# A change to a kernel

A Trainium2 kernel in Tile. Each change is traced through the code before it is run; then its result is given, and at the end why.

## The inputs

From the reference program:

~~~python
D_MODEL = 4096
BATCH = 1
SEQ = 256
DEPTH = 1
D_MIX = D_MODEL
D_GLA = D_MIX // 2
D_S5 = D_MIX - D_GLA
GLA_HEADS = 4
GLA_DK_TOTAL = D_GLA // 2
GLA_DK = GLA_DK_TOTAL // GLA_HEADS
GLA_DV = D_GLA // GLA_HEADS
GLA_GATE_RANK = 16
GLA_GATE_TAU = 16.0
GLA_CHUNK = 64
S5_GROUP = 16
S5_GROUPS = D_S5 // S5_GROUP
S5_STATE = 64
S5_DT_MIN = 1e-3
S5_DT_MAX = 1e-1
DEEPNORM_ALPHA = (2.0 * DEPTH) ** 0.25
DEEPNORM_BETA = (8.0 * DEPTH) ** -0.25
NORM_EPS = 1e-5
SPLIT_IDX = (
    GLA_DK_TOTAL,
    2 * GLA_DK_TOTAL,
    2 * GLA_DK_TOTAL + D_GLA,
    2 * GLA_DK_TOTAL + D_GLA + GLA_GATE_RANK,
    2 * GLA_DK_TOTAL + 2 * D_GLA + GLA_GATE_RANK,
    2 * GLA_DK_TOTAL + 2 * D_GLA + GLA_GATE_RANK + D_S5,
)
D_IN = 2 * GLA_DK_TOTAL + 2 * D_GLA + GLA_GATE_RANK + 2 * D_S5
kernel_name = 'hymba_gla_s5_deepnorm_adaln'
_first_inputs = setup_inputs
_narrow_inputs = setup_inputs
~~~

The reference program's inputs, by name, type and shape:

~~~text
x: float32 [1, 256, 4096]
c: float32 [1, 4096]
w_ada: float32 [1, 4096, 12288]
b_ada: float32 [1, 12288]
w_in: float32 [1, 4096, 10256]
w_gla_gate: float32 [1, 16, 1024]
b_gla_gate: float32 [1, 1024]
gla_norm_g: float32 [1, 512]
s5_lambda_re: float32 [1, 128, 64]
s5_lambda_im: float32 [1, 128, 64]
s5_log_dt: float32 [1, 128]
s5_b_re: float32 [1, 128, 64, 16]
s5_b_im: float32 [1, 128, 64, 16]
s5_c_re: float32 [1, 128, 16, 64]
s5_c_im: float32 [1, 128, 16, 64]
s5_d: float32 [1, 2048]
w_glu: float32 [1, 2048, 2048]
b_glu: float32 [1, 2048]
w_out: float32 [1, 4096, 4096]
ln_g: float32 [1, 4096]
ln_b: float32 [1, 4096]
~~~

## The kernel

This version passes the check below.

~~~python
import math
from contextlib import ExitStack, contextmanager
import numpy as np
import concourse.bass as bass
import concourse.tile as tile
from concourse import mybir
from concourse._compat import with_exitstack
F32 = mybir.dt.float32
F32R = mybir.dt.float32r
I32 = mybir.dt.int32
U32 = mybir.dt.uint32
AF = mybir.ActivationFunctionType
ALU = mybir.AluOpType
PSUM = bass.MemoryType.PSUM
P = 128
D = 4096
SEQ = 256
NH = 4
CH = 64
NCH = SEQ // CH
TAU = 16.0
DK_SCALE = 256 ** -0.5
DV = 512
EPS = 1e-5
ALPHA = 2.0 ** 0.25
NPAIR = 64
NB = 4
SPS, RAWS, HIS, LOS, T0 = 20, 6, 3, 3, 5
LATE, BG_LATE = 60, 100
ADA_LEAD = 1
RATES = (1.3, 0.85)
GATE_RATES = (1.2, 0.2, 0.7, 0.6, 0.6)
PAIRED = (6, 7, 7, 7, 7, 8, 7)
KINDS = (
    [("zs", i) for i in range(4)]
    + [("u", i) for i in range(4)]
    + [("qk", 0), ("va", 0), ("vb", 0), ("zg", 0)]
    + [c for h in range(1, 4) for c in (("qk", h), ("v", h), ("zg", h))]
)
WIDTHS = {"va": 256, "vb": 272}
FIRST_V = KINDS.index(("vb", 0))
S5_AT = KINDS.index(("qk", 0))
TAGS = {"rows": ("gr", 1), "x": ("s2", 4), "ta": ("s2", 4), "w1": ("s2", 4), "lam": ("s2", 4), "bc": ("s1", 2), "sc1": ("s0", 2), "sc2": ("s0", 2)}
COL0 = {"v": 2048, "zg": 4112, "u": 6160, "zs": 8208}
class Emit:
    def __init__(self, tc, ctx, io):
        self.tc, self.nc, self.io = tc, tc.nc, io
        pool = lambda name, bufs, **k: ctx.enter_context(tc.tile_pool(name=name, bufs=bufs, **k))
        self.cp = pool("cp", 1)
        self.sp = pool("sp", SPS)
        self.bp = pool("bp", 1)
        self.rp = pool("rp", RAWS)
        self.wp = pool("wp", HIS)
        self.tp = pool("tp", 1)
        self.dp = pool("dp", 1, space=bass.MemoryType.DRAM)
        self.mm = pool("mm", 2, space=PSUM)
        self.px = pool("px", 2, space=PSUM)
        self.pz = pool("pz", 2, space=PSUM)
        self.n = 0
    def nm(self, s):
        self.n += 1
        return f"{s}_{self.n}"
    def slot(self, shape, dt=F32, name="s"):
        return self.sp.tile(shape, dt, tag="s4", name=self.nm(name))
    def raw(self, shape, src):
        t = self.rp.tile(shape, F32, tag="raw", name=self.nm("raw"))
        self.nc.sync.dma_start(out=t, in_=src)
        return t
    def banks(self):
        return self.mm.tile([P, 2, 512], F32, tag="mm", name=self.nm("mm"))
    def xbank(self, shape=(P, 512)):
        return self.px.tile(list(shape), F32, tag="px", name=self.nm("px"))
    def zbank(self, shape=(P, 512)):
        return self.pz.tile(list(shape), F32, tag="pz", name=self.nm("pz"))
    def tmp(self, shape, tag):
        n = int(np.prod(shape[1:]))
        slot, bufs = TAGS.get(tag) or (("g2", 4) if n > 64 else ("t0", T0))
        return self.tp.tile(list(shape), F32, tag=slot, name=self.nm(tag), bufs=bufs)
    @contextmanager
    def later(self, n):
        self.tc.cur_priority = self.tc.cur_priority + n
        yield
        self.tc.cur_priority = self.tc.cur_priority - n
    def split(self, src):
        nc = self.nc
        hi = self.wp.tile(list(src.shape), F32R, tag="hi", name=self.nm("hi"))
        lo = self.wp.tile(list(src.shape), F32R, tag="lo", name=self.nm("lo"), bufs=LOS)
        nc.scalar.copy(out=hi, in_=src)
        nc.vector.tensor_tensor(out=lo, in0=src, in1=hi.bitcast(F32), op=ALU.subtract)
        return hi, lo
    def consts(self):
        nc, cp, io = self.nc, self.cp, self.io
        def load(name, shape, src):
            t = cp.tile(shape, F32, name=name)
            nc.sync.dma_start(out=t, in_=src)
            return t
        self.ct = load("ct", [P, 32], io["c_col"])
        self.silu_c = cp.tile([P, 32], F32, name="silu_c")
        nc.scalar.activation(out=self.silu_c, in_=self.ct, func=AF.Silu)
        self.ones = cp.tile([P, 1], F32, name="ones")
        nc.vector.memset(self.ones, 1.0)
        self.bada = load("bada", [P, 2, 32], io["b_ada_ss"])
        self.bglu = load("bglu", [P, 16], io["b_glu"])
        self.bgate = load("bgate", [P, 8], io["b_gla_gate"])
        self.ident = load("ident", [P, P], io["ident"])
        self.eye4 = load("eye4", [P, 32], io["eye4"])
        self.causal = load("causal", [P, P], io["causal"])
        self.smask = load("smask", [P, SEQ], io["smask"])
        self.dcol = load("dcol", [32, 64], io["s5_d"])
        self.gg = load("gg", [P, DV // P], io["gla_norm_g"])
    def ada_sums(self, piece):
        nc = self.nc
        self.rows = rows = self.tmp([P, 1024], "rows")
        for kt in range(32):
            t = self.raw([P, 1024], self.io["ada"][piece, kt])
            c = self.silu_c[:, kt : kt + 1]
            if kt == 0:
                nc.vector.tensor_scalar(out=rows, in0=t, scalar1=c, scalar2=None, op0=ALU.mult)
            else:
                nc.vector.scalar_tensor_tensor(out=rows, in0=t, scalar=c, in1=rows, op0=ALU.mult, op1=ALU.add)
            yield
    def ada_steps(self, unit):
        nc, io = self.nc, self.io
        xs = [self.tmp([P, 2, SEQ], "x") for _ in range(2)]
        for i in range(2):
            nc.gpsimd.dma_start(out=xs[i], in_=io["xT"][:, unit * 4 + 2 * i : unit * 4 + 2 * i + 2, :])
        yield from self.ada_sums(unit)
        ps = self.xbank([P, 2, 4, 64])[:, :, :, 0]
        for s in range(2):
            for kt in range(4):
                nc.tensor.matmul(ps[:, s, kt : kt + 1], lhsT=self.rows[:, 512 * s + kt * P : 512 * s + kt * P + P],
                                 rhs=self.ones[:, 0:1], start=True, stop=True)
        m1 = self.tmp([P, 2, 4], "m1")
        nc.vector.tensor_tensor(out=m1, in0=ps, in1=self.bada[:, :, unit * 4 : unit * 4 + 4], op=ALU.add)
        nc.vector.tensor_scalar(out=m1[:, 1], in0=m1[:, 1], scalar1=1.0, scalar2=None, op0=ALU.add)
        hi = self.slot([P, 4, SEQ], F32R, "hhi")
        lo = self.slot([P, 4, SEQ], F32R, "hlo")
        for kt in range(4):
            x = xs[kt // 2][:, kt % 2]
            nc.scalar.activation(out=x, in_=x, func=AF.Identity, scale=m1[:, 1, kt : kt + 1], bias=m1[:, 0, kt : kt + 1])
            nc.scalar.copy(out=hi[:, kt], in_=x)
            nc.vector.tensor_tensor(out=lo[:, kt], in0=x, in1=hi[:, kt].bitcast(F32), op=ALU.subtract)
        self.h[unit] = (hi, lo)
        yield
    def alloc_acc(self):
        acc = lambda name, n: [self.slot([P, 2, 512], name=name) for _ in range(n)]
        zsu = self.bp.tile([P, 8, 2, 512], F32, tag="b32", name="zsu")
        self.acc = {"qk": acc("qk", NH), "v": acc("v", NH), "zg": acc("zg", NH),
                    "zs": [zsu[:, i] for i in range(4)], "u": [zsu[:, 4 + i] for i in range(4)]}
        self.glr = self.cp.tile([P, 2, 16], F32, name="glr")
        self.glrt = self.cp.tile([16, SEQ], F32, name="glrt")
        self.zsd = self.dp.tile([P, 16, SEQ], F32, tag="zsd", name="zsd")
    def win_chunk(self, idx, units, first, last):
        nc, io = self.nc, self.io
        kind, i = KINDS[idx]
        w = WIDTHS.get(kind, 512)
        ps = self.banks()
        for n, unit in enumerate(units):
            hhi, hlo = self.h[unit]
            for half in range(2):
                src = io[f"w_{kind}"][2 * unit + half] if kind in WIDTHS else io["w_in"][idx - 2 * (idx > FIRST_V), 2 * unit + half]
                whi, wlo = self.split(self.raw([P, 2, w], src))
                todo = [(m, kt, t, r) for ts in (((hhi, whi), (hlo, whi)), ((hhi, wlo),)) for m in range(2) for kt in range(2) for t, r in ts]
                begun, left = set(), [t[0] for t in todo]
                for m, kt, t, r in todo:
                    left.remove(m)
                    st = n + half == 0 and m not in begun
                    en = n == len(units) - 1 and half == 1 and m not in left
                    begun.add(m)
                    nc.tensor.matmul(ps[:, m, 0:w], lhsT=t[:, 2 * half + kt, m * P : m * P + P], rhs=r[:, kt], start=st, stop=en)
        if kind == "va":
            parts = [(self.acc["v"][0][:, :, 0:256], ps[:, :, 0:256])]
        elif kind == "vb":
            parts = [(self.acc["v"][0][:, :, 256:512], ps[:, :, 0:256]), (self.glr, ps[:, :, 256:272])]
        else:
            parts = [(self.acc[kind][i], ps)]
        for d, p in parts:
            if first:
                nc.scalar.copy(out=d, in_=p)
            else:
                nc.vector.tensor_tensor(out=d, in0=p, in1=d, op=ALU.add)
        if not last:
            return
        dst = parts[0][0]
        if kind == "zg":
            nc.scalar.activation(out=dst, in_=dst, func=AF.Silu)
        if kind == "zs":
            for half in range(2):
                st = self.tmp([P, 2, SEQ], "zst")
                nc.scalar.activation(out=st, in_=self.turned(dst, 2 * half), func=AF.Silu)
                nc.gpsimd.dma_start(out=self.zsd[:, 4 * i + 2 * half : 4 * i + 2 * half + 2], in_=st)
        if kind == "u":
            self.s5_u4(i)
        if kind == "vb":
            tp = self.xbank()[0:16, 0:SEQ]
            for m in range(2):
                nc.tensor.transpose(out=tp[:, m * P : m * P + P], in_=self.glr[:, m], identity=self.ident)
            nc.scalar.copy(out=self.glrt, in_=tp)
    def turned(self, src, t0):
        tp = self.xbank([P, 2, SEQ])
        for t in range(2):
            for m in range(2):
                self.nc.tensor.transpose(out=tp[:, t, m * P : m * P + P], in_=src[:, m, (t0 + t) * P : (t0 + t + 1) * P], identity=self.ident)
        return tp
    def exp_exact(self, out, x, t):
        v = self.nc.vector
        C = 12582912.0
        xc, n, r, p, b = t
        v.tensor_scalar(out=xc, in0=x, scalar1=-170.0, scalar2=170.0, op0=ALU.max, op1=ALU.min)
        v.tensor_scalar(out=n, in0=xc, scalar1=math.log2(math.e), scalar2=C, op0=ALU.mult, op1=ALU.add)
        v.tensor_scalar(out=n, in0=n, scalar1=-C, scalar2=None, op0=ALU.add)
        v.scalar_tensor_tensor(out=r, in0=n, scalar=-0.693359375, in1=xc, op0=ALU.mult, op1=ALU.add)
        v.scalar_tensor_tensor(out=r, in0=n, scalar=2.12194440e-4, in1=r, op0=ALU.mult, op1=ALU.add)
        v.tensor_scalar(out=p, in0=r, scalar1=1.0 / 5040, scalar2=None, op0=ALU.mult)
        for k in (720, 120, 24, 6, 2, 1):
            v.scalar_tensor_tensor(out=p, in0=p, scalar=1.0 / k, in1=r, op0=ALU.add, op1=ALU.mult)
        v.tensor_scalar(out=p, in0=p, scalar1=1.0, scalar2=None, op0=ALU.add)
        for _ in range(2):
            v.tensor_scalar(out=xc, in0=n, scalar1=-126.0, scalar2=127.0, op0=ALU.max, op1=ALU.min)
            v.tensor_tensor(out=n, in0=n, in1=xc, op=ALU.subtract)
            v.tensor_scalar(out=xc, in0=xc, scalar1=127.0, scalar2=8388608.0, op0=ALU.add, op1=ALU.mult)
            v.tensor_copy(out=b, in_=xc)
            v.tensor_tensor(out=p, in0=p, in1=b.bitcast(F32), op=ALU.mult)
        v.tensor_copy(out=out, in_=p)
    def sincos(self, sin, cos, z, t):
        v = self.nc.vector
        C = 12582912.0
        k, r, r2, s, c, m, a, b = t
        v.tensor_scalar(out=k, in0=z, scalar1=2.0 / math.pi, scalar2=C, op0=ALU.mult, op1=ALU.add)
        v.tensor_scalar(out=k, in0=k, scalar1=-C, scalar2=None, op0=ALU.add)
        v.scalar_tensor_tensor(out=r, in0=k, scalar=-1.5703125, in1=z, op0=ALU.mult, op1=ALU.add)
        v.scalar_tensor_tensor(out=r, in0=k, scalar=-4.837512969970703125e-4, in1=r, op0=ALU.mult, op1=ALU.add)
        v.scalar_tensor_tensor(out=r, in0=k, scalar=-7.54978995489188216e-8, in1=r, op0=ALU.mult, op1=ALU.add)
        v.tensor_tensor(out=r2, in0=r, in1=r, op=ALU.mult)
        v.tensor_scalar(out=s, in0=r2, scalar1=-1.9515295891e-4, scalar2=8.3321608736e-3, op0=ALU.mult, op1=ALU.add)
        v.tensor_tensor(out=s, in0=s, in1=r2, op=ALU.mult)
        v.scalar_tensor_tensor(out=s, in0=s, scalar=-1.6666654611e-1, in1=r2, op0=ALU.add, op1=ALU.mult)
        v.tensor_tensor(out=s, in0=s, in1=r, op=ALU.mult)
        v.tensor_tensor(out=s, in0=s, in1=r, op=ALU.add)
        v.tensor_scalar(out=c, in0=r2, scalar1=2.443315711809948e-5, scalar2=-1.388731625493765e-3, op0=ALU.mult, op1=ALU.add)
        v.tensor_tensor(out=c, in0=c, in1=r2, op=ALU.mult)
        v.scalar_tensor_tensor(out=c, in0=c, scalar=4.166664568298827e-2, in1=r2, op0=ALU.add, op1=ALU.mult)
        v.scalar_tensor_tensor(out=c, in0=c, scalar=-0.5, in1=r2, op0=ALU.add, op1=ALU.mult)
        v.tensor_scalar(out=c, in0=c, scalar1=1.0, scalar2=None, op0=ALU.add)
        v.tensor_scalar(out=m, in0=k, scalar1=0.25, scalar2=C, op0=ALU.mult, op1=ALU.add)
        v.tensor_scalar(out=m, in0=m, scalar1=-C, scalar2=None, op0=ALU.add)
        v.scalar_tensor_tensor(out=m, in0=m, scalar=-4.0, in1=k, op0=ALU.mult, op1=ALU.add)
        v.tensor_tensor(out=a, in0=m, in1=m, op=ALU.mult)
        v.tensor_scalar(out=a, in0=a, scalar1=1.0, scalar2=None, op0=ALU.is_equal)
        v.tensor_scalar(out=b, in0=a, scalar1=-1.0, scalar2=1.0, op0=ALU.mult, op1=ALU.add)
        v.tensor_tensor(out=r, in0=a, in1=c, op=ALU.mult)
        v.tensor_tensor(out=r2, in0=b, in1=s, op=ALU.mult)
        v.tensor_tensor(out=r, in0=r, in1=r2, op=ALU.add)
        v.tensor_scalar(out=k, in0=m, scalar1=-0.5, scalar2=None, op0=ALU.is_lt)
        v.scalar_tensor_tensor(out=k, in0=m, scalar=1.5, in1=k, op0=ALU.is_gt, op1=ALU.add)
        v.tensor_scalar(out=k, in0=k, scalar1=-2.0, scalar2=1.0, op0=ALU.mult, op1=ALU.add)
        v.tensor_tensor(out=sin, in0=r, in1=k, op=ALU.mult)
        v.tensor_tensor(out=r, in0=a, in1=s, op=ALU.mult)
        v.tensor_tensor(out=r2, in0=b, in1=c, op=ALU.mult)
        v.tensor_tensor(out=r, in0=r, in1=r2, op=ALU.add)
        v.tensor_scalar(out=k, in0=m, scalar1=0.5, scalar2=None, op0=ALU.is_gt)
        v.scalar_tensor_tensor(out=k, in0=m, scalar=-1.5, in1=k, op0=ALU.is_lt, op1=ALU.add)
        v.tensor_scalar(out=k, in0=k, scalar1=-2.0, scalar2=1.0, op0=ALU.mult, op1=ALU.add)
        v.tensor_tensor(out=cos, in0=r, in1=k, op=ALU.mult)
    def cmul(self, out, a, b, t):
        v = self.nc.vector
        v.tensor_tensor(out=t, in0=a[:, 0:1].broadcast_to([P, 2, 64]), in1=b, op=ALU.mult)
        v.tensor_tensor(out=out, in0=a[:, 1:2].broadcast_to([P, 2, 64]), in1=b[:, ::-1], op=ALU.mult)
        v.tensor_tensor(out=out[:, 0], in0=t[:, 0], in1=out[:, 0], op=ALU.subtract)
        v.tensor_tensor(out=out[:, 1], in0=t[:, 1], in1=out[:, 1], op=ALU.add)
    def s5_params(self):
        nc, cp = self.nc, self.cp
        v = nc.vector
        lam = self.tmp([P, 3, 64], "lam")
        nc.gpsimd.dma_start(out=lam, in_=self.io["s5_lam"])
        sc = self.slot([P, 13, 64], name="s5scratch")
        ib = sc[:, 12].bitcast(I32)
        lr, li, ld = lam[:, 0], lam[:, 1], lam[:, 2]
        s = [sc[:, i] for i in range(12)]
        dt, zr, zi, mag = s[0], s[1], s[2], s[3]
        self.exp_exact(dt, ld, (s[4], s[5], s[6], s[7], ib))
        v.tensor_tensor(out=zr, in0=lr, in1=dt, op=ALU.mult)
        v.tensor_tensor(out=zi, in0=li, in1=dt, op=ALU.mult)
        self.exp_exact(mag, zr, (s[4], s[5], s[6], s[7], ib))
        self.pw = cp.tile([P, 3, 4, 64], F32, name="pw")
        self.af = cp.tile([P, 3, 4, 64], F32, name="af")
        self.a4 = cp.tile([P, 2, 2, 64], F32, name="a4")
        pw, af, a4 = self.pw, self.af, self.a4
        sn, cs = s[0], s[1]
        self.sincos(sn, cs, zi, s[4:12])
        a = sc[:, 10:12]
        v.tensor_tensor(out=a[:, 0], in0=mag, in1=cs, op=ALU.mult)
        v.tensor_tensor(out=a[:, 1], in0=mag, in1=sn, op=ALU.mult)
        den, nr, t, w = s[2], s[3], s[4], s[5]
        ni = a[:, 1]
        v.tensor_tensor(out=den, in0=lr, in1=lr, op=ALU.mult)
        v.tensor_tensor(out=t, in0=li, in1=li, op=ALU.mult)
        v.tensor_tensor(out=den, in0=den, in1=t, op=ALU.add)
        v.reciprocal(out=den, in_=den)
        v.tensor_scalar(out=nr, in0=a[:, 0], scalar1=-1.0, scalar2=None, op0=ALU.add)
        f = af[:, 0:2, 0]
        v.tensor_tensor(out=t, in0=nr, in1=lr, op=ALU.mult)
        v.tensor_tensor(out=w, in0=ni, in1=li, op=ALU.mult)
        v.tensor_tensor(out=t, in0=t, in1=w, op=ALU.add)
        v.tensor_tensor(out=f[:, 0], in0=t, in1=den, op=ALU.mult)
        v.tensor_tensor(out=t, in0=ni, in1=lr, op=ALU.mult)
        v.tensor_tensor(out=w, in0=nr, in1=li, op=ALU.mult)
        v.tensor_tensor(out=t, in0=t, in1=w, op=ALU.subtract)
        v.tensor_tensor(out=f[:, 1], in0=t, in1=den, op=ALU.mult)
        t2 = sc[:, 6:8]
        for k in range(1, 4):
            self.cmul(af[:, 0:2, k], a, af[:, 0:2, k - 1], t2)
        v.tensor_copy(out=pw[:, 1:3, 3], in_=a)
        for k in range(2, -1, -1):
            self.cmul(pw[:, 1:3, k], a, pw[:, 1:3, k + 1], t2)
        for o, i in ((pw[:, 0], pw[:, 2]), (af[:, 1], af[:, 1]), (af[:, 2], af[:, 0])):
            v.tensor_scalar(out=o, in0=i, scalar1=-1.0, scalar2=None, op0=ALU.mult)
        p4 = pw[:, 1:3, 0]
        for i in range(2):
            v.tensor_copy(out=a4[:, 0, i], in_=p4[:, 0])
        v.tensor_scalar(out=a4[:, 1, 0], in0=p4[:, 1], scalar1=-1.0, scalar2=None, op0=ALU.mult)
        v.tensor_copy(out=a4[:, 1, 1], in_=p4[:, 1])
        self.pad = [cp.tile([P, NB, 2, 4, 2, 16], F32, name=f"pad{i}") for i in range(2)]
        self.w0 = [cp.tile([P, NB, P], F32, name=f"w0_{i}") for i in range(2)]
        for t in self.pad + self.w0:
            nc.gpsimd.memset(t, 0.0)
    def pad_products(self, pad, src, co, m, on_act=False):
        nc = self.nc
        sh = [P, NB, 8, 16]
        ts = []
        for part, m in enumerate((m, 1 - m)):
            t = self.tmp(sh, "ta")
            c = co[:, m : m + 2].rearrange("p r k n -> p n (r k)").unsqueeze(3).broadcast_to(sh)
            nc.vector.tensor_tensor(out=t, in0=src[:, :, part, :].unsqueeze(2).broadcast_to(sh), in1=c, op=ALU.mult)
            ts.append(t.rearrange("p n r h -> p (n r) h"))
        if on_act:
            nc.vector.tensor_tensor(out=ts[0], in0=ts[0], in1=ts[1], op=ALU.add)
        for g in range(2):
            sl = slice(64 * g, 64 * g + 64)
            o = pad[sl, :, :, :, g, :].rearrange("p n r k h -> p (n r k) h")
            if on_act:
                nc.scalar.copy(out=o, in_=ts[0][sl])
            else:
                nc.vector.tensor_tensor(out=o, in0=ts[0][sl], in1=ts[1][sl], op=ALU.add)
    def s5_u4(self, i):
        nc = self.nc
        self.u4.append(self.slot([P, 16, 64], name="u4"))
        for half in range(2):
            uv = self.turned(self.acc["u"][i], 2 * half).rearrange("p t (c j) -> p t j c", j=4)
            for a in range(4):
                for j in range(4):
                    nc.scalar.copy(out=self.u4[i][32 * j : 32 * j + 32, 8 * half + a : 8 * half + 8 : 4, :], in_=uv[32 * a : 32 * a + 32, :, j, :])
    def s5_load(self, src):
        t = self.tmp([P, NB, src.shape[2], 16], "bc")
        self.nc.gpsimd.dma_start(out=t, in_=src)
        return t
    def s5_inputs(self):
        nc = self.nc
        flat = "p k g h -> p (k g h)"
        e = self.bp.tile([P, 162, 2, 32], F32, tag="b32", name="e")
        self.e, self.bcols = [e[:, 1:65], e[:, 98:162]], e[:, 65:97]
        nc.gpsimd.memset(e[:, 0:98:97], 0.0)
        self.moved = [e[:, 0:97], e[:, 65:161]]
        scans = [self.s5_scan(0), self.s5_scan(1)]
        self.scans = scans
        nb = NPAIR // NB
        scan = lambda b, n: drive(scans[0], n) if b >= 8 else None
        loads = {b: self.s5_load(self.io["s5_b"][b]) for b in range(2)}
        prep = lambda b: self.pad_products(self.pad[b % 2], loads.pop(b), self.pw[:, :, :, b * NB : (b + 1) * NB], 1, True)
        prep(0)
        for b in range(nb):
            pad, w1s = self.pad[b % 2], []
            for n2 in range(NB // 2):
                tps = self.zbank([P, 2, 2, P])
                for m in range(2):
                    for ri in range(2):
                        nc.tensor.transpose(out=tps[:, m, ri], in_=pad[:, 2 * n2 + m, ri].rearrange(flat), identity=self.ident)
                w1s.append(self.tmp([P, 2, 2, P], "w1"))
                nc.scalar.copy(out=w1s[-1], in_=tps)
                if n2 == 0 and b + 1 < nb:
                    prep(b + 1)
                    if b + 2 < nb:
                        loads[b + 2] = self.s5_load(self.io["s5_b"][b + 2])
                scan(b, 3)
                yield
            eps = self.zbank([P, 2, 64, NB])
            for n in range(NB):
                pr = b * NB + n
                for ri in range(2):
                    nc.tensor.matmul(eps[:, ri, :, n], lhsT=w1s[n // 2][:, n % 2, ri], rhs=self.u4[pr // 16][:, pr % 16, :],
                                     start=True, stop=True)
            n0 = b * NB % 32
            nc.scalar.copy(out=self.e[b // 8][:, :, :, n0 : n0 + NB].rearrange("p c r n -> p r c n"), in_=eps)
            scan(b, 2)
            yield
    def s5_scan(self, h):
        v, e = self.nc.vector, self.e[h]
        a = self.a4[:, :, :, 32 * h : 32 * h + 32]
        for c in range(1, 64):
            t1 = self.tmp([P, 2, 32], "sc1")
            t2 = self.tmp([P, 2, 32], "sc2")
            v.tensor_tensor(out=t1, in0=a[:, 0], in1=e[:, c - 1], op=ALU.mult)
            v.tensor_tensor(out=t2, in0=a[:, 1], in1=e[:, c - 1, ::-1], op=ALU.mult)
            v.tensor_tensor(out=t1, in0=t1, in1=e[:, c], op=ALU.add)
            v.tensor_tensor(out=e[:, c], in0=t1, in1=t2, op=ALU.add)
            yield
    def s5_prep(self, b):
        if b % 8 == 0:
            self.nc.gpsimd.dma_start(out=self.bcols, in_=self.io["s5_bd"][b // 8])
        ct = self.s5_load(self.io["s5_c"][b]) if self.ct_next is None else self.ct_next
        self.ct_next = self.s5_load(self.io["s5_c"][b + 1]) if b + 1 < NPAIR // NB else None
        self.pad_products(self.pad[b % 2], ct, self.af[:, :, :, b * NB : (b + 1) * NB], 0)
        sh = [32, NB, 32]
        self.nc.vector.tensor_tensor(out=self.dd[b % 2][0:32], in0=self.eye4[0:32].unsqueeze(1).broadcast_to(sh),
                                     in1=self.dcol[:, b * NB : (b + 1) * NB].unsqueeze(2).broadcast_to(sh), op=ALU.mult)
    def s5_states(self, b):
        nc = self.nc
        pad = self.pad[b % 2]
        moved = self.moved[b // 8]
        y0, l0 = ((0, 65), (32, 0))[b // 8]
        yps = self.zbank([P, NB, P])
        for n in range(NB):
            for ri in range(2):
                nc.tensor.matmul(yps[:, n, 0 : moved.shape[1]], lhsT=pad[:, n, ri].rearrange("p k g h -> p (k g h)"),
                                 rhs=moved[:, :, ri, (b * NB + n) % 32], start=ri == 0, stop=ri == 1)
        kt = self.tmp([P, NB, 32], "kt")
        nc.vector.tensor_tensor(out=kt, in0=yps[:, :, l0 : l0 + 32], in1=self.dd[b % 2], op=ALU.add)
        ys = self.tmp([P, NB, 64], "ys")
        nc.scalar.copy(out=ys, in_=yps[:, :, y0 : y0 + 64])
        return kt, ys
    def s5_lags(self, b, kt):
        nc = self.nc
        w0 = self.w0[b % 2]
        kps = self.xbank()[:, 0:P]
        nc.tensor.transpose(out=kps, in_=kt.rearrange("p n h -> p (n h)"), identity=self.ident)
        for n in range(NB):
            for j in range(4):
                nc.scalar.copy(out=w0[32 * j : 32 * j + 32, n, 32 * j : P], in_=kps[32 * n : 32 * n + 32, 0 : P - 32 * j])
    def s5_outputs(self):
        nc = self.nc
        nb = NPAIR // NB
        self.y = []
        self.ct_next = None
        self.dd = [self.cp.tile([P, NB, 32], F32, name=f"dd{i}") for i in range(2)]
        for t in self.dd:
            nc.gpsimd.memset(t, 0.0)
        self.s5_prep(0)
        yield
        nxt = None
        for b in range(-1, nb):
            ys = nxt
            if b < 7:
                drive(self.scans[1], 4)
            if b + 1 < nb:
                kt, nxt = self.s5_states(b + 1)
            if b + 2 < nb:
                self.s5_prep(b + 2)
            yield
            if b < 7:
                drive(self.scans[1], 4)
            if b >= 0:
                o = self.zbank([P, NB, 64])
                for n in range(NB):
                    pr = b * NB + n
                    nc.tensor.matmul(o[:, n], lhsT=self.w0[b % 2][:, n], rhs=self.u4[pr // 16][:, pr % 16, :], start=True, stop=True)
                nc.vector.tensor_tensor(out=o, in0=o, in1=ys, op=ALU.add)
                if b % 4 == 0:
                    self.y.append(self.slot([P, 4, SEQ], name="y"))
                yv = self.y[-1][:, b % 4].rearrange("p (j c) -> p j c", j=4)
                for a in range(NB):
                    for j in range(4):
                        nc.scalar.activation(out=yv[32 * a : 32 * a + 32, j], in_=o[32 * j : 32 * j + 32, a], func=AF.Gelu_apprx_tanh)
                yield
            if b + 1 < nb:
                self.s5_lags(b + 1, kt)
                yield
    def glu_prepare(self):
        nc = self.nc
        yhl = self.bp.tile([P, 4, 2, 4, SEQ], F32R, tag="b32", name="yhl")
        self.yh = [yhl[:, q, 0] for q in range(4)]
        self.yl = [yhl[:, q, 1] for q in range(4)]
        for q in range(4):
            nc.scalar.copy(out=self.yh[q], in_=self.y[q])
            nc.vector.tensor_tensor(out=self.yl[q], in0=self.y[q], in1=self.yh[q].bitcast(F32), op=ALU.subtract)
    def glu_chunk(self, cc):
        nc, io = self.nc, self.io
        q, t0 = cc // 2, 2 * (cc % 2)
        ps = self.banks()[:, 0].rearrange("p (m t) -> p m t", m=2)
        if cc % 2 == 0:
            zs = self.slot([P, 4, SEQ], name="zsq")
            nc.gpsimd.dma_start(out=zs, in_=self.zsd[:, 4 * q : 4 * q + 4])
            yq = self.y[q].rearrange("p t (j c) -> p t j c", j=4)
            nc.vector.tensor_tensor(out=yq, in0=yq, in1=zs.rearrange("p t (c j) -> p t j c", j=4), op=ALU.mult)
        for u in range(4):
            raw = self.raw([P, 4, 256], io["w_glu"][cc, u])
            whi, wlo = self.split(raw)
            todo = [(m, kt, w, t) for ts in (((whi, self.yh[u]), (whi, self.yl[u])), ((wlo, self.yh[u]),))
                    for m in range(2) for kt in range(4) for w, t in ts]
            for j, (m, kt, w, t) in enumerate(todo):
                nc.tensor.matmul(ps[:, m], lhsT=w[:, kt, m * P : m * P + P], rhs=t[:, kt, :],
                                 start=u == 0 and j == 0, stop=u == 3 and j == len(todo) - 1)
            yield
        sg = self.tmp([P, 2, SEQ], "sg")
        for m in range(2):
            nc.scalar.activation(out=sg[:, m], in_=ps[:, m], func=AF.Sigmoid, bias=self.bglu[:, 2 * cc + m : 2 * cc + m + 1])
        nc.vector.tensor_tensor(out=sg, in0=self.y[q][:, t0 : t0 + 2], in1=sg, op=ALU.mult)
        if cc % 2 == 0:
            self.oh[4 + q] = self.slot([P, 4, SEQ], F32R, "ohi")
            self.ol[4 + q] = self.slot([P, 4, SEQ], F32R, "olo")
        hi, lo = (t[4 + q][:, t0 : t0 + 2].rearrange("p t (c j) -> p t j c", j=4) for t in (self.oh, self.ol))
        sg = sg.rearrange("p t (j c) -> p t j c", j=4)
        nc.scalar.copy(out=hi, in_=sg)
        nc.vector.tensor_tensor(out=lo, in0=sg, in1=hi.bitcast(F32), op=ALU.subtract)
    def gla_head(self, h):
        nc = self.nc
        v = nc.vector
        qk = self.slot([P, 2, 2, SEQ], name="qkt")
        q, k = qk[:, 0], qk[:, 1]
        ps = self.xbank([P, 2, SEQ])
        wg = self.tmp([16, 2, P], "wg")
        nc.gpsimd.dma_start(out=wg, in_=self.io["w_gla_gate"][:, h])
        for t in range(2):
            nc.tensor.matmul(ps[:, t], lhsT=wg[:, t], rhs=self.glrt, start=True, stop=True)
        x = self.tmp([P, 2, SEQ], "gx")
        for t in range(2):
            nc.scalar.activation(out=x[:, t], in_=ps[:, t], func=AF.Identity, bias=self.bgate[:, 2 * h + t : 2 * h + t + 1])
        l = self.tmp([P, 2, SEQ], "gl")
        nc.scalar.activation(out=l, in_=x, func=AF.Abs)
        nc.scalar.activation(out=l, in_=l, func=AF.Exp, scale=-1.0)
        nc.scalar.activation(out=l, in_=l, func=AF.Ln, bias=self.ones[:, 0:1])
        v.scalar_tensor_tensor(out=x, in0=x, scalar=0.0, in1=l, op0=ALU.min, op1=ALU.subtract)
        for t in range(2):
            v.tensor_tensor_scan(out=l[:, t], data0=self.smask, data1=x[:, t], initial=0.0, op0=ALU.mult, op1=ALU.add)
        ds_ = self.tmp([P, 2, NCH, NCH], "ds")
        nc.gpsimd.memset(ds_, 0.0)
        lv = l.rearrange("p t (c n) -> p t c n", n=CH)
        for c in range(1, NCH):
            v.tensor_tensor(out=ds_[:, :, c, 0:c], in0=ds_[:, :, c - 1, 0:c],
                            in1=lv[:, :, c - 1, CH - 1 : CH].broadcast_to([P, 2, c]), op=ALU.add)
        nc.scalar.activation(out=ds_, in_=ds_, func=AF.Exp, scale=1.0 / TAU)
        nc.scalar.activation(out=x, in_=l, func=AF.Exp, scale=1.0 / TAU)
        v.scalar_tensor_tensor(out=q, in0=self.turned(self.acc["qk"][h], 0), scalar=DK_SCALE, in1=x, op0=ALU.mult, op1=ALU.mult)
        nc.scalar.activation(out=x, in_=l, func=AF.Exp, scale=-1.0 / TAU)
        v.tensor_tensor(out=k, in0=self.turned(self.acc["qk"][h], 2), in1=x, op=ALU.mult)
        ap = self.xbank([P, 3, P])
        kv = k.rearrange("p t (c n) -> p t c n", n=CH)
        for c in range(NCH):
            njt = 1 if c < 2 else 2
            if c == 0:
                kd = k
            else:
                kd = self.tmp([P, 2, 2 * njt, CH], f"kd{njt}")
                v.tensor_tensor(out=kd, in0=kv[:, :, 0 : 2 * njt],
                                in1=ds_[:, :, c, 0 : 2 * njt].unsqueeze(3).broadcast_to([P, 2, 2 * njt, CH]), op=ALU.mult)
                kd = kd.rearrange("p t c n -> p t (c n)")
            for jt in range(njt):
                o = ap[:, jt + c // 2, CH * (c % 2) : CH * (c % 2) + CH]
                for t in range(2):
                    nc.tensor.matmul(o, lhsT=kd[:, t, jt * P : jt * P + P], rhs=q[:, t, c * CH : c * CH + CH],
                                     start=t == 0, stop=t == 1)
        att = self.tmp([P, 3, P], "att")
        nc.gpsimd.memset(att, 0.0)
        v.tensor_copy(out=att[:, 1], in_=ap[:, 1])
        for i in (0, 2):
            v.copy_predicated(att[:, i], self.causal.bitcast(U32), ap[:, i])
        zg = self.acc["zg"][h]
        ss = self.tmp([P, 2], "ss")
        ops = []
        for it in range(2):
            ps = self.xbank()
            for jt in range(it + 1):
                nc.tensor.matmul(ps, lhsT=att[:, jt + it], rhs=self.acc["v"][h][:, jt], start=jt == 0, stop=jt == it)
            sq = self.tmp([P, DV], "sq")
            nc.scalar.activation(out=sq, in_=ps, func=AF.Square, accum_out=ss[:, it : it + 1])
            ops.append(ps)
        rs = self.rsqrt(ss, 1.0 / DV, 2)
        for it in range(2):
            v.scalar_tensor_tensor(out=zg[:, it], in0=ops[it], scalar=rs[:, it : it + 1], in1=zg[:, it],
                                   op0=ALU.mult, op1=ALU.mult)
        o = zg
        hi = self.slot([P, 4, SEQ], F32R, "ohi")
        lo = self.slot([P, 4, SEQ], F32R, "olo")
        for it in range(2):
            tp = self.xbank([P, 4, P])
            for t in range(4):
                nc.tensor.transpose(out=tp[:, t], in_=o[:, it, t * P : t * P + P], identity=self.ident)
            for t in range(4):
                ht, g = hi[:, t, it * P : it * P + P], self.gg[:, t : t + 1]
                nc.scalar.activation(out=ht, in_=tp[:, t], func=AF.Copy, scale=g)
                v.scalar_tensor_tensor(out=lo[:, t, it * P : it * P + P], in0=tp[:, t], scalar=g, in1=ht.bitcast(F32),
                                       op0=ALU.mult, op1=ALU.subtract)
        self.oh[h], self.ol[h] = hi, lo
    def rsqrt(self, x, scale, n):
        v = self.nc.vector
        a = self.tmp([P, n], "rsa")
        y = self.tmp([P, n], "rsy")
        t = self.tmp([P, n], "rst")
        v.tensor_scalar(out=a, in0=x, scalar1=scale, scalar2=EPS, op0=ALU.mult, op1=ALU.add)
        v.tensor_copy(out=t, in_=a.bitcast(I32))
        v.tensor_scalar(out=t, in0=t, scalar1=-0.5, scalar2=1597463007.0, op0=ALU.mult, op1=ALU.add)
        v.tensor_copy(out=y.bitcast(I32), in_=t)
        for _ in range(3):
            v.scalar_tensor_tensor(out=t, in0=y, scalar=-0.5, in1=y, op0=ALU.mult, op1=ALU.mult)
            v.tensor_tensor(out=t, in0=t, in1=a, op=ALU.mult)
            v.scalar_tensor_tensor(out=y, in0=t, scalar=1.5, in1=y, op0=ALU.add, op1=ALU.mult)
        return y
    def gate_steps(self):
        nc, io = self.nc, self.io
        self.gates = []
        for qd in range(4):
            yield from self.ada_sums(8 + qd)
            gate = self.dp.tile([1, 1024], F32, tag=f"gate{qd}", name=f"gate{qd}")
            for j in range(2):
                b = self.tmp([1, 512], "gb")
                nc.gpsimd.dma_start(out=b, in_=io["b_ada_g"][:, qd * 1024 + j * 512 : qd * 1024 + j * 512 + 512])
                ps = self.xbank()
                nc.tensor.matmul(ps[0:1], lhsT=self.ones[:, 0:1], rhs=self.rows[:, 512 * j : 512 * j + 512], start=True, stop=True)
                nc.vector.tensor_tensor(out=b, in0=ps[0:1], in1=b, op=ALU.add)
                nc.gpsimd.dma_start(out=gate[:, 512 * j : 512 * j + 512], in_=b)
            self.gates.append(gate)
    def wout(self, cc, half):
        nc, io = self.nc, self.io
        ps = self.banks()
        for n4 in range(4):
            hi, lo = self.oh[4 * half + n4], self.ol[4 * half + n4]
            for n2 in range(2):
                raw = self.raw([P, 2, 512], io["w_out"][cc, half * 8 + n4 * 2 + n2])
                whi, wlo = self.split(raw)
                todo = [(m, it, t, w) for ts in (((hi, whi), (lo, whi)), ((hi, wlo),)) for m in range(2) for it in range(2) for t, w in ts]
                first, last = n4 + n2 == 0, n4 + n2 == 4
                for j, (m, it, t, w) in enumerate(todo):
                    nc.tensor.matmul(ps[:, it], lhsT=t[:, 2 * n2 + m, it * P : it * P + P], rhs=w[:, m],
                                     start=first and j in (0, 2), stop=last and j >= len(todo) - 2)
                yield
        if half == 0:
            self.part[cc] = self.slot([P, 2, 512], name="part")
            nc.scalar.copy(out=self.part[cc], in_=ps)
        else:
            nc.vector.tensor_tensor(out=self.part[cc], in0=ps, in1=self.part[cc], op=ALU.add)
        yield
    def residual(self, cc):
        nc, io = self.nc, self.io
        v = nc.vector
        r = self.part[cc]
        x = self.slot([P, 2, 512], name="xo")
        nc.gpsimd.dma_start(out=x, in_=io["x_tok"][cc])
        g = self.tmp([P, 1, 512], "lng")
        nc.gpsimd.dma_start(out=g[:, 0], in_=io["ln_g"][cc * 512 : cc * 512 + 512].partition_broadcast(P))
        gate = self.tmp([P, 1, 512], "gate")
        nc.gpsimd.dma_start(out=gate[:, 0], in_=self.gates[cc // 2][0, 512 * (cc % 2) : 512 * (cc % 2) + 512].partition_broadcast(P))
        v.tensor_tensor(out=r, in0=r, in1=gate.broadcast_to([P, 2, 512]), op=ALU.mult)
        v.scalar_tensor_tensor(out=r, in0=x, scalar=ALPHA, in1=r, op0=ALU.mult, op1=ALU.add)
        for it in range(2):
            v.bn_stats(out=self.stats[:, it, cc], in_=r[:, it])
        return lambda: v.tensor_tensor(out=r, in0=r, in1=g.broadcast_to([P, 2, 512]), op=ALU.mult)
    def ln_rows(self):
        nc = self.nc
        x = self.tmp([P, 2, 32], "lnx")
        nc.gpsimd.dma_start(out=x, in_=self.io["ln_gb"])
        hi, lo = (self.wp.tile([P, 2, 32], F32R, tag=t, name=f"ln{t}", bufs=None if t == "hi" else LOS) for t in ("hi", "lo"))
        nc.scalar.copy(out=hi, in_=x)
        nc.vector.tensor_tensor(out=lo, in0=x, in1=hi.bitcast(F32), op=ALU.subtract)
        self.lnd = self.dp.tile([5, D], F32R, tag="lnd", name="lnd")
        for i, (t, j) in enumerate(((hi, 0), (hi, 0), (lo, 0), (hi, 1), (lo, 1))):
            nc.gpsimd.dma_start(out=self.lnd[i].rearrange("(p n) -> p n", p=P), in_=t[:, j])
    def layer_norm(self, rest):
        nc, io = self.nc, self.io
        v = nc.vector
        gb = self.bp.tile([5, 8, 512], F32R, tag="b32", name="gbr")
        nc.gpsimd.dma_start(out=gb, in_=self.lnd.rearrange("r (c n) -> r c n", n=512))
        cols = self.tmp([P, 2, 5], "ncols")
        nc.gpsimd.memset(cols, 1.0)
        mv = self.tmp([P, 2, 2], "mv")
        for it in range(2):
            v.bn_aggr(out=mv[:, it], in_=self.stats[:, it].rearrange("p c s -> p (c s)"))
        rs = self.rsqrt(mv[:, :, 1], 1.0, 2)
        nm = self.tmp([P, 2], "nm")
        v.scalar_tensor_tensor(out=nm, in0=mv[:, :, 0], scalar=-1.0, in1=rs, op0=ALU.mult, op1=ALU.mult)
        nh = self.tmp([P, 2], "nh")
        v.tensor_copy(out=nh.bitcast(F32R), in_=nm)
        for j in (0, 2):
            v.tensor_copy(out=cols[:, :, j], in_=nh)
        v.tensor_tensor(out=cols[:, :, 1], in0=nm, in1=nh, op=ALU.subtract)
        tp = self.xbank()[0:5, 0 : 2 * P].rearrange("r (i p) -> r i p", i=2)
        for it in range(2):
            nc.tensor.transpose(out=tp[:, it], in_=cols[:, it], identity=self.ident)
        nt = self.wp.tile([5, 2, P], F32R, tag="hi", name="nt")
        nc.scalar.copy(out=nt, in_=tp)
        rest()
        for cc in range(8):
            r = self.part[cc]
            ps = self.banks()
            for it in range(2):
                nc.tensor.matmul(ps[:, it], lhsT=nt[:, it], rhs=gb[:, cc], start=True, stop=True)
                v.scalar_tensor_tensor(out=r[:, it], in0=r[:, it], scalar=rs[:, it : it + 1], in1=ps[:, it], op0=ALU.mult, op1=ALU.add)
            nc.sync.dma_start(out=io["out"][:, cc * 512 : cc * 512 + 512].rearrange("(i p) n -> p i n", p=P), in_=r)
def drive(g, n=1):
    for _ in range(n):
        if next(g, "end") == "end":
            return False
    return True
class Stages:
    def __init__(self, *stages):
        self.stages, self.due = list(stages), 0.0
    def step(self, rate=None):
        if self.stages:
            g, r = self.stages[0]
            self.due += r if rate is None else rate
            n = int(self.due)
            self.due -= n
            if not drive(g, n):
                self.stages.pop(0)
                self.due = 0.0
    def finish(self):
        for g, _ in self.stages:
            drive(g, 999)
        self.stages = []
def chain(*gs):
    for g in gs:
        yield from g
def win_plan():
    nch = len(KINDS)
    paired = [[]]
    for b in range(1, 8):
        n = PAIRED[b - 1]
        paired.append(list(range(nch - n, nch) if b % 2 == 1 else range(n)))
    paired.append([])
    plan = []
    for b in range(8):
        pairs = [(n, [b - 1, b]) for n in paired[b]]
        alone = [(n, [b]) for n in range(nch) if n not in paired[b] + paired[b + 1]]
        plan.append(alone + pairs if b == 7 else pairs + alone)
    return plan
@with_exitstack
def hymba_layer(ctx: ExitStack, tc: tile.TileContext, io):
    em = Emit(tc, ctx, io)
    em.h = {}
    em.part = {}
    em.consts()
    em.alloc_acc()
    em.stats = em.cp.tile([P, 2, 8, 6], F32, name="stats")
    em.oh, em.ol = [None] * 8, [None] * 8
    drive(em.ada_steps(0), 99)
    with em.later(LATE):
        em.s5_params()
        em.ln_rows()
    em.u4 = []
    s5 = Stages((em.s5_inputs(), RATES[0]), (em.s5_outputs(), RATES[1]))
    nch = len(KINDS)
    ada = chain(*[em.ada_steps(u) for u in range(1, 8)])
    plan = win_plan()
    marks, at = [], 0
    for b, visits in enumerate(plan):
        marks.append(at)
        at += sum(len(us) for _, us in visits)
    marks[0], pos, done = 0, 0, 0
    gt = Stages((em.gate_steps(), 1))
    for b, visits in enumerate(plan):
        for n, us in visits:
            last = us[-1] == 7
            em.win_chunk(n, us, us[0] == 0, last)
            pos += len(us)
            want = round(33 * np.interp(pos + ADA_LEAD, marks, range(8)))
            drive(ada, want - done)
            done = max(done, want)
            kind, i = KINDS[n]
            steps = range(len(us) if kind in WIDTHS else 2 * len(us))
            if b == 7:
                for _ in steps:
                    gt.step(GATE_RATES[0] if n < S5_AT else GATE_RATES[1])
            if last and n >= S5_AT:
                with em.later(LATE):
                    for _ in steps:
                        s5.step()
                if kind == "zg":
                    em.gla_head(i)
    for cc in range(8):
        for i, _ in enumerate(em.wout(cc, 0)):
            if i < 8:
                with em.later(BG_LATE):
                    s5.step()
                gt.step(GATE_RATES[2])
    s5.finish()
    em.glu_prepare()
    for cc in range(8):
        for _ in em.glu_chunk(cc):
            gt.step(GATE_RATES[3])
    left = []
    for cc in range(8):
        for i, _ in enumerate(em.wout(cc, 1)):
            gt.step(GATE_RATES[4])
            if i == 4 and left and len(em.gates) > left[0] // 2:
                em.residual(left.pop(0))()
        left.append(cc)
    gt.finish()
    for cc in left[:-1]:
        em.residual(cc)()
    em.layer_norm(em.residual(left[-1]))
def _layout(inputs):
    a = {k: np.asarray(v) for k, v in inputs.items()}
    f = np.ascontiguousarray
    d = {}
    x = a["x"][0]
    d["xT"] = f(x.T.reshape(32, P, SEQ).transpose(1, 0, 2))
    d["x_tok"] = f(x.reshape(2, P, 8, 512).transpose(2, 1, 0, 3))
    d["c_col"] = f(a["c"].reshape(32, P).T)
    w = a["w_ada"][0]
    ss = w[:, : 2 * D].reshape(32, P, 2, 8, 512).transpose(3, 0, 1, 2, 4).reshape(8, 32, P, 1024)
    gate = w[:, 2 * D :].reshape(32, P, 4, 1024).transpose(2, 0, 1, 3)
    d["ada"] = np.concatenate([ss, gate])
    d["b_ada_ss"] = f(a["b_ada"][0, : 2 * D].reshape(2, 32, P).transpose(2, 0, 1))
    d["b_ada_g"] = f(a["b_ada"][:, 2 * D :])
    w = a["w_in"][0]
    pieces = lambda c0, n: w[:, c0 : c0 + n].reshape(16, 2, P, n).transpose(0, 2, 1, 3)
    chunk = lambda kind, i: (np.concatenate([pieces(256 * i, 256), pieces(1024 + 256 * i, 256)], 3) if kind == "qk"
                             else pieces(COL0[kind] + 512 * i, 512))
    d["w_in"] = f(np.stack([chunk(kind, i) for kind, i in KINDS if kind not in WIDTHS]))
    d["w_va"], d["w_vb"] = f(pieces(2048, 256)), np.concatenate([pieces(2304, 256), pieces(4096, 16)], 3)
    d["w_gla_gate"] = f(a["w_gla_gate"][0].reshape(16, NH, 2, P))
    d["b_gla_gate"] = f(a["b_gla_gate"][0].reshape(8, P).T)
    d["gla_norm_g"] = f(a["gla_norm_g"][0].reshape(DV // P, P).T)
    pairs = lambda t: t.reshape(NPAIR, 2, 64).transpose(1, 2, 0).reshape(P, NPAIR)
    ldt = np.broadcast_to(a["s5_log_dt"][0][:, None], (128, 64))
    d["s5_lam"] = f(np.stack([pairs(a["s5_lambda_re"][0]), pairs(a["s5_lambda_im"][0]), pairs(ldt)], 1))
    bl = lambda t: t.reshape(NPAIR, 2, 64, 16).transpose(1, 2, 0, 3).reshape(P, NPAIR, 16)
    cl = lambda t: t.reshape(NPAIR, 2, 16, 64).transpose(1, 3, 0, 2).reshape(P, NPAIR, 16)
    cut = lambda re, im: np.stack([re, im], 2).reshape(P, NPAIR // NB, NB, 2, 16).transpose(1, 0, 2, 3, 4)
    b, c = cut(bl(a["s5_b_re"][0]), bl(a["s5_b_im"][0])), cut(cl(a["s5_c_re"][0]), cl(a["s5_c_im"][0]))
    bd = np.zeros((2, P, 2, 16, 2, 32), np.float32)
    flat = np.stack([bl(a["s5_b_re"][0]), bl(a["s5_b_im"][0])], 3).reshape(P, 2, 32, 16, 2).transpose(1, 0, 3, 4, 2)
    for g in range(2):
        bd[:, 64 * g : 64 * g + 64, g] = flat[:, 64 * g : 64 * g + 64]
    d["s5_b"], d["s5_c"], d["s5_bd"] = f(b), f(c), bd.reshape(2, P, 32, 2, 32)
    d["s5_d"] = f(a["s5_d"][0].reshape(64, 32).T)
    d["w_glu"] = f(a["w_glu"][0].reshape(4, 4, P, 8, 256).transpose(3, 0, 2, 1, 4))
    d["b_glu"] = f(a["b_glu"][0].reshape(16, P).T)
    d["w_out"] = f(a["w_out"][0].reshape(16, 2, P, 8, 512).transpose(3, 0, 2, 1, 4))
    d["ln_g"] = f(a["ln_g"][0])
    d["ln_gb"] = f(np.stack([a["ln_g"].reshape(P, 32), a["ln_b"].reshape(P, 32)], 1))
    d["ident"] = np.eye(P, dtype=np.float32)
    d["eye4"] = np.tile(np.eye(32, dtype=np.float32), (4, 1))
    d["causal"] = np.triu(np.ones((P, P), np.float32))
    sm = np.ones((P, SEQ), np.float32)
    sm[:, ::CH] = 0.0
    d["smask"] = sm
    return d
def kernel(**inputs):
    import concourse.bacc as _bacc
    from concourse.bass_utils import run_bass_kernel_spmd as _run
    d = _layout(inputs)
    nc = _bacc.Bacc("TRN2", target_bir_lowering=False, num_devices=1, dynamic_dma_scratch_size=8192)
    io = {}
    for name, t in d.items():
        io[name] = nc.dram_tensor(f"in_{name}", t.shape, mybir.dt.from_np(t.dtype), kind="ExternalInput").ap()
    io["out"] = nc.dram_tensor("out_0", (SEQ, D), F32, kind="ExternalOutput").ap()
    with tile.TileContext(nc, schedule_with_timeline_sim=True) as tc:
        hymba_layer(tc, io)
    r = _run(nc, [{f"in_{k}": t for k, t in d.items()}], core_ids=[0])
    return r.results[0]["out_0"].reshape(1, SEQ, D)
~~~

## The check

Each version is built for the chip and then run in the instruction-level simulator with its race detector on. The run must end, and the outputs must be finite and agree with the reference within bounds. A version can fail by a data race, a semaphore race, a deadlock, NaN or inf, wrong values, a read of memory that it has not written, or a refusal by the build. The simulator fills memory that was never written with NaN and refuses most reads of bytes that still belong to an earlier tile. Tile gives a tile its slot at its first write; tiles of one tag take their slots in the order in which the code first writes them, while other ready work may be reordered; a deadlock over slots is found when the kernel is built.

## Change 1, to the kernel above

~~~diff
--- before.py
+++ after.py
@@ -29,11 +29,11 @@
 LATE, BG_LATE = 60, 100
 ADA_LEAD = 1
 RATES = (1.3, 0.85)
-GATE_RATES = (1.2, 0.2, 0.7, 0.6, 0.6)
+GATE_RATES = (0.85, 0.85, 0.85, 0.85, 0.85)
 PAIRED = (6, 7, 7, 7, 7, 8, 7)
 KINDS = (
-    [("zs", i) for i in range(4)]
-    + [("u", i) for i in range(4)]
+    [("u", i) for i in range(4)]
+    + [("zs", i) for i in range(4)]
     + [("qk", 0), ("va", 0), ("vb", 0), ("zg", 0)]
     + [c for h in range(1, 4) for c in (("qk", h), ("v", h), ("zg", h))]
 )
@@ -108,13 +108,18 @@
         self.smask = load("smask", [P, SEQ], io["smask"])
         self.dcol = load("dcol", [32, 64], io["s5_d"])
         self.gg = load("gg", [P, DV // P], io["gla_norm_g"])
-    def ada_sums(self, piece):
+    def ada_sums(self, piece, aside=False):
         nc = self.nc
         self.rows = rows = self.tmp([P, 1024], "rows")
         for kt in range(32):
             t = self.raw([P, 1024], self.io["ada"][piece, kt])
             c = self.silu_c[:, kt : kt + 1]
-            if kt == 0:
+            if aside:
+                o = t if kt else rows
+                nc.scalar.activation(out=o, in_=t, func=AF.Copy, scale=c)
+                if kt:
+                    nc.gpsimd.tensor_tensor(out=rows, in0=t, in1=rows, op=ALU.add)
+            elif kt == 0:
                 nc.vector.tensor_scalar(out=rows, in0=t, scalar1=c, scalar2=None, op0=ALU.mult)
             else:
                 nc.vector.scalar_tensor_tensor(out=rows, in0=t, scalar=c, in1=rows, op0=ALU.mult, op1=ALU.add)
@@ -364,7 +369,9 @@
         scans = [self.s5_scan(0), self.s5_scan(1)]
         self.scans = scans
         nb = NPAIR // NB
-        scan = lambda b, n: drive(scans[0], n) if b >= 8 else None
+        def scan(b, n):
+            with self.later(-LATE):
+                drive(scans[0], n if b >= 8 else 0)
         loads = {b: self.s5_load(self.io["s5_b"][b]) for b in range(2)}
         prep = lambda b: self.pad_products(self.pad[b % 2], loads.pop(b), self.pw[:, :, :, b * NB : (b + 1) * NB], 1, True)
         prep(0)
@@ -449,15 +456,15 @@
         nxt = None
         for b in range(-1, nb):
             ys = nxt
-            if b < 7:
-                drive(self.scans[1], 4)
+            with self.later(-BG_LATE):
+                drive(self.scans[1], 6)
             if b + 1 < nb:
                 kt, nxt = self.s5_states(b + 1)
             if b + 2 < nb:
                 self.s5_prep(b + 2)
             yield
-            if b < 7:
-                drive(self.scans[1], 4)
+            with self.later(-BG_LATE):
+                drive(self.scans[1], 6)
             if b >= 0:
                 o = self.zbank([P, NB, 64])
                 for n in range(NB):
@@ -514,8 +521,8 @@
     def gla_head(self, h):
         nc = self.nc
         v = nc.vector
-        qk = self.slot([P, 2, 2, SEQ], name="qkt")
-        q, k = qk[:, 0], qk[:, 1]
+        qk = self.acc["qk"][h]
+        q, k = (qk[:, t].rearrange("p (t n) -> p t n", t=2) for t in range(2))
         ps = self.xbank([P, 2, SEQ])
         wg = self.tmp([16, 2, P], "wg")
         nc.gpsimd.dma_start(out=wg, in_=self.io["w_gla_gate"][:, h])
@@ -539,9 +546,10 @@
                             in1=lv[:, :, c - 1, CH - 1 : CH].broadcast_to([P, 2, c]), op=ALU.add)
         nc.scalar.activation(out=ds_, in_=ds_, func=AF.Exp, scale=1.0 / TAU)
         nc.scalar.activation(out=x, in_=l, func=AF.Exp, scale=1.0 / TAU)
-        v.scalar_tensor_tensor(out=q, in0=self.turned(self.acc["qk"][h], 0), scalar=DK_SCALE, in1=x, op0=ALU.mult, op1=ALU.mult)
+        tq, tk = (self.turned(qk, t) for t in (0, 2))
+        v.scalar_tensor_tensor(out=q, in0=tq, scalar=DK_SCALE, in1=x, op0=ALU.mult, op1=ALU.mult)
         nc.scalar.activation(out=x, in_=l, func=AF.Exp, scale=-1.0 / TAU)
-        v.tensor_tensor(out=k, in0=self.turned(self.acc["qk"][h], 2), in1=x, op=ALU.mult)
+        v.tensor_tensor(out=k, in0=tk, in1=x, op=ALU.mult)
         ap = self.xbank([P, 3, P])
         kv = k.rearrange("p t (c n) -> p t c n", n=CH)
         for c in range(NCH):
@@ -608,7 +616,7 @@
         nc, io = self.nc, self.io
         self.gates = []
         for qd in range(4):
-            yield from self.ada_sums(8 + qd)
+            yield from self.ada_sums(8 + qd, True)
             gate = self.dp.tile([1, 1024], F32, tag=f"gate{qd}", name=f"gate{qd}")
             for j in range(2):
                 b = self.tmp([1, 512], "gb")
~~~

### Trace

1. The diff, hunk by hunk:
- `GATE_RATES` becomes 0.85 throughout, which moves the trace positions of `gate_steps` (tags `raw`, `rows`, `gb`, `px`). `KINDS` puts `u` at indices 0-3 and `zs` at 4-7.
- `ada_sums` gains `aside`: ScalarE scales the raw tile in place and GpSimd adds it into `rows`.
- `scan` in `s5_inputs` runs under priority −60, and drives 0 steps for b < 8.
- `s5_outputs` drives `scans[1]` 6 steps twice per b, for every b, under priority −100.
- `gla_head` drops the `qkt` slot. q and k are views of `acc["qk"][h]`.
- `turned` is called for both halves before q is written.
- `gate_steps` passes `True` for `aside`.

2. KINDS order. Do the weight indices still match? `_layout` stacks `w_in` by iterating over `KINDS`, and the read uses `idx - 2 * (idx > FIRST_V)`. va and vb stay at 9 and 10, and `S5_AT` stays 8. `plan` depends on indices only. The accumulator views are picked by kind: zs in `zsu[:, i]`, u in `zsu[:, 4 + i]`. In b=7 the alone visits are 0..13, so `s5_u4(0..3)` runs at n=0..3, after `em.u4 = []`, with i ascending. The swap is consistent.

3. Slots of tag `s4` (20). `u4` is now first written four visits earlier. Is h[5] gone by then? `paired[6]` = range(8) uses h[5] and h[6] in b=6, and b=7 uses only [7] or [6,7]. Live at b=7: 12 acc, 4 for h[6] and h[7], 4 for u4, which totals exactly 20. h[7] is traced before: ada work reaches 231 = 33·7 at `marks[7]`−1. `s5scratch` belongs to the start. The fill equals that of the old order at n=7, and no later allocation is needed to free h[5].

4. Tag `b32` (1 buffer). `e` takes the slot of `zsu`. The last reads of `zsu` are the `turned` calls for n=0..7, and `s5_inputs` first runs at n ≥ 8. The zs reads now come last instead of the u reads, yet still ahead of `e`.

5. `aside`, trip kt=0: `o = rows`, ACT writes `rows` = t·c. Trip kt=1: ACT writes t in place, then GpSimd computes rows = t + rows. Trips 16 and 31 are the same. Every operand is float32 in SBUF, with c a [P,1] column, so GpSimd touches no PSUM. `AF.Copy` with a [P,1] scale is the form `gla_head` already issues. Could successive Pool adds race between Q7 cores? The Trainium skill's GPSIMD reference warns only where an instruction reads partitions another core wrote. Here each core rereads its own 16, and the tile dependencies through `rows` are tracked besides. Product and sum round separately, about 1 ulp each over 32 terms, which is small.

6. Release of raw and rows. A raw slot (6) is released after the GpSimd add. That add needs only the earlier adds and the ACT scaling. kt=0 of the next piece needs `rows` (1 buffer) freed by the previous piece's two matmuls, which are traced earlier and need `px`. Are px tiles ever held across a yield where a gate step can enter? `turned`, `s5_lags` and `gla_head` allocate and consume `xbank` with no yield in between. So every px holder's readers are traced before the gate's request.

7. Tag `g2` (4 buffers). `gb` has 512 elements, so it lands here. During `s5_outputs`, `ys`, `nxt` and `kt` can be live across yields: three. The first `gb` takes the fourth. Its chain (DMA, add, DMA out) depends on `rows` and px only, so it frees itself for the second. No wait on later work appears at any gate rate.

8. Gate counts. `gate_steps` has 128 yields. b=7: 16 + 38 = 54 steps, 45 calls. First `wout`: 64 steps, about 54, total about 100. GLU: 32 steps, about 27, total about 127. The remaining call or two fall in `wout(0,1)`, so `residual` runs at i=4 from cc=1 onward. Does `residual(0)` read a finished part? `left.append(cc)` follows the end of `wout(cc,1)`, and `len(em.gates) > left[0] // 2` guards the gate. After cc=7, left = [7], `left[:-1]` is empty and `residual(7)` goes to `layer_norm`. At that time s4 holds 8 oh/ol and 8 part plus `xo`, below 20.

9. Scan 0. b=8..15 drives 3+3+2 = 8 each, 64 ≥ 63 steps. It reads `e[0]` columns filled by b=0..7, all traced earlier. For b < 8, `drive(g, 0)` does nothing.

10. Scan 1. 12 steps per b, so 63 are done at b=4. `s5_states(8)` is reached at b=7, so `moved[1]` reads finished values. Later drives hit an exhausted generator and return False. Scan 1 touches columns 98..161 of `e`, while `moved[0]` covers 0..96 and `bcols` 65..96, so early running touches nothing they read. Both `later` blocks contain no yield, so `cur_priority` is restored. Lower numbers only reorder ready work. `sc1`/`sc2` share tag `s0`, first written in code order, and each pair is released within its step.

11. `gla_head` in place. `acc["qk"][h]` is [P,2,512]; `qk[:, 0]` rearranged is [P,2,256], the old q shape. `turned(qk, 0)` reads columns 0..255 of both m, and `turned(qk, 2)` reads 256..511 of both m. Writing q destroys all of m=0, k all of m=1. Is any transpose left after the first write? `tq, tk = (self.turned(qk, t) for t in (0, 2))` is unpacked before the write, so tracking orders the writes after all eight transposes. Nobody reads the raw accumulator later.

12. px there: gate `ps`, tq, tk. tk takes the slot of `ps`, whose ACT readers are traced before. `ap` waits for q's or k's read, both traced earlier. On one x buffer, the second Exp follows q's read of x.

13. s4 without `qkt`: hi and lo of head 0 need two slots out of a full 20. `acc["qk"][0]` is released after the `ap` matmuls and `acc["v"][0]` after the att matmuls, both before `hi` is first written. The later y/part order hangs on the unchanged `RATES` and yield counts: 8 free slots plus one for each of u4[0], u4[1], u4[2] as b passes 3, 7, 11; part[7] follows b=15.

14. Weighing. No buffer grows, and every moved read has its writer ahead of it. The riskiest access is q written over the accumulator being transposed, and the `tq, tk` line closes it. The next is the full s4 at head 0, closed by step 13. What remains is a builder or slot-order surprise in the denser gate interleaving. The forecast is a pass.

Verdict before the run: it passes the check (chance of passing: 85 in 100).

### Result

The version passed the check. It also gave the right result on a Trainium2 chip.

## Why change 1 passed

A near version deadlocked:

~~~text
DeadlockException: Deadlock detected!
Tile e_6934 (needed by I-6935, InstMemset from kernel.py::367) is waiting for a slot of tag 'b32' of pool 'bp' (bufs=1); all of that tag's slots are held by zsu_108.
Tile bc_1412_7353 (needed by I-7354, InstDMACopy from kernel.py::360) is waiting for a slot of tag 's1' of pool 'tp' (bufs=2); all of that tag's slots are held by bc_1355_7083, bc_1371_7159.
Tile pz_1367_7145 (needed by I-7146, InstMatmult from kernel.py::384) is waiting for a slot of tag 'pz' of pool 'pz' (bufs=2); all of that tag's slots are held by pz_1341_7012, pz_1366_7135.
[cut]
~~~

From that version to this one:

~~~diff
--- before.py
+++ after.py
@@ -34,7 +34,7 @@
 KINDS = (
     [("u", i) for i in range(4)]
+    + [("zs", i) for i in range(4)]
     + [("qk", 0), ("va", 0), ("vb", 0), ("zg", 0)]
     + [c for h in range(1, 4) for c in (("qk", h), ("v", h), ("zg", h))]
-    + [("zs", i) for i in range(4)]
 )
 WIDTHS = {"va": 256, "vb": 272}
~~~

The easiest break is the single `b32` buffer. `zsu` holds the accumulators of both `zs` and `u`, and `e` in `s5_inputs` needs the same slot. `S5_AT = KINDS.index(("qk", 0))` lets `s5_inputs` start only from the `qk` visit. In this version `+ [("zs", i) for i in range(4)]` stands ahead of `("qk", 0)`, so indices 0 to 7 are the `u` and `zs` chunks. Their last accesses to `zsu`, the reads by `turned`, are all traced before the memset of `e`.

The near version put the `zs` line at the end. There `S5_AT` is 4 and the `zs` chunks are 17 to 20. `e` was requested while those chunks still had to accumulate into `zsu` and read it. The message says this: `e_6934` (I-6935) waits for tag `b32`, "held by zsu_108". The `bc` and `pz` waits are likely the backlog of the S5 work behind `e`. The list is cut, so the link that closes the cycle is not shown.

The rule, one `bufs=1` slot freed only after its holder's last access, comes from the code and the message.

The in-place q and k hold by `tq, tk = (self.turned(qk, t) for t in (0, 2))`.

The trace in hindsight. The forecast was right. Step 4 decided it: the last `zsu` reads are at n=0..7 and `s5_inputs` starts at n ≥ 8. Step 14 ranked the q overwrite and full `s4` above this, but the near run broke at `b32`.

Step 6 is false in one count: "`rows` (1 buffer) freed by the previous piece's two matmuls". For the first gate piece the previous holder is `ada_steps(7)`, with 2·4 = 8 matmuls; they are traced earlier, so the closure stands.

Recounted and true: 54 steps and 45 calls in b=7, then 100 and 127; 63 scan steps done at b=4; 20 slots of `s4`.

Step 10's "only reorder ready work" rested on builder behaviour. The pass settles the doubts about slots in step 14.

To carry over. When a reorder moves chunks around the point where later work starts, check that every access to a tile in a `bufs=1` tag is traced before the next tile of that tag is first written, and recompute any start index derived from the order.
